# A change to a kernel

A Trainium2 kernel in raw Bass. Each change is traced through the code before it is run; then its result is given, and at the end why.

## The inputs

From the reference program:

~~~python
D_MODEL = 2048
BATCH = 1
SEQ = 512
DEPTH = 2
DEC_BATCH = 8
DEC_SEQ = 1
PAST_LEN = 512
PAGE_SIZE = 128
N_A = DEPTH // 2
N_B = DEPTH - N_A
D_POOL = D_MODEL
POOL_WINDOWS = (2, 4, 8, 16)
N_POOL_GROUPS = len(POOL_WINDOWS)
POOL_GROUP = D_POOL // N_POOL_GROUPS
POOL_BUF = max(POOL_WINDOWS) - 1
HEAD_DIM = 128
N_HEADS = D_MODEL // HEAD_DIM
N_KV = 4
GROUP_REP = N_HEADS // N_KV
D_ATT = N_HEADS * HEAD_DIM
D_KV = N_KV * HEAD_DIM
N_BRANCH = 3
CMP_LEN = 32
CMP_STRIDE = 16
SLC_BLOCK = 64
N_SEL = 8
WINDOW = 512
N_BUCKETS = 32
MAX_DISTANCE = 128
Q_BLOCK = 32
RMS_EPS = 1e-6
SCALE = HEAD_DIM ** -0.5
NEG_INF = -1e30
FORCE_SCORE = 1e9
kernel_name = 'yoco_pool_nsa_decode_step'
~~~

The reference program's inputs, by name, type and shape:

~~~text
x_prompt: float32 [1, 512, 2048]
x_sample: float32 [8, 1, 2048]
state_pool: float32 [1, 8, 15, 2048]
cache_k_cmp: float32 [40, 128, 4, 128]
cache_v_cmp: float32 [40, 128, 4, 128]
cache_k_slc: float32 [40, 128, 4, 128]
cache_v_slc: float32 [40, 128, 4, 128]
state_k_win: float32 [8, 512, 4, 128]
state_v_win: float32 [8, 512, 4, 128]
page_table: int32 [8, 4]
c_prompt: float32 [1, 2048]
c_sample: float32 [8, 2048]
g_norm: float32 [2, 2048]
w_ada: float32 [2, 2048, 6144]
b_ada: float32 [2, 6144]
w_in_a: float32 [1, 2048, 4096]
w_grp: float32 [1, 4, 512, 512]
pool_scale: float32 [1, 2048]
w_out_a: float32 [1, 2048, 2048]
g_kv: float32 [2048]
w_kv: float32 [2048, 3072]
pe_k: float32 [32, 128]
w_ck1: float32 [4096, 128]
w_ck2: float32 [128, 128]
pe_v: float32 [32, 128]
w_cv1: float32 [4096, 128]
w_cv2: float32 [128, 128]
rel_bias: float32 [32, 16]
w_in_b: float32 [1, 2048, 8240]
w_out_b: float32 [1, 2048, 2048]
g_final: float32 [2048]
~~~

## The kernel

This version passes the check below. Parts that the changes do not touch are left out, as marked.

~~~python
from contextlib import ExitStack
import numpy as np
import concourse.bass as bass
from concourse import mybir
F32 = mybir.dt.float32
F32R = mybir.dt.float32r
I32 = mybir.dt.int32
ALU = mybir.AluOpType
ACT = mybir.ActivationFunctionType
AX = mybir.AxisListType
P = 128
DM = 2048
KT = DM // P
TP, TS = 512, 8
T = TP + TS
HT = T // 2
NT = TP // P
ML = 48
NC = 9
NH, NKV, REP, HD = 16, 4, 4, 128
NBR = 3
PB = 15
WINDOWS = (2, 4, 8, 16)
NCMP = 31
CL, CS_ = 32, 16
NPG = 4
GLEN = 1025
SCALE = float(HD) ** -0.5
EPS = 1e-6
NEG = -1e30
C_ID, C_ONE, C_RSUM, C_CNT, C_SELP, C_SEL19, C_OVL, C_IOTA, C_VIS, C_EPS, C_MSK, C_ROW = 0, 128, 256, 384, 448, 480, 489, 498, 505, 506, 507, 571
NCONST = 571 + 8
def shape_constants():
    c = np.zeros((P, NCONST), np.float32)
    c[:, C_ID:C_ID + P] = np.eye(P)
    c[:, C_ONE:C_ONE + P] = 1.0
    row = np.arange(P)
    same = (row[:, None] // 4) == (row[None, :] // 4)
    c[:, C_RSUM:C_RSUM + P] = same
    for g, w in enumerate(WINDOWS):
        c[:, C_CNT + 16 * g:C_CNT + 16 * g + 16] = 1.0 / np.minimum(np.arange(16) + 1, w)
        for b in range(TS):
            for t in range(PB):
                c[b * PB + t, C_SELP + 8 * g + b] = float(t >= PB + 1 - w)
    for j in range(NC):
        c[j, C_SEL19 + j] = c[NC + j, C_SEL19 + j] = 1.0
    c[2 * NC, C_SEL19:C_SEL19 + NC] = 1.0
    for g in range(NKV):
        for n in range(NCMP):
            for j in range(9):
                o = min(16 * n + 32, 64 * j + 64) - max(16 * n, 64 * j)
                c[g * NCMP + n, C_OVL + j] = max(o, 0) / CL
    c[:, C_IOTA:C_IOTA + 7] = np.arange(1, 8)
    c[:, C_VIS] = row >= CL - 1
    c[:, C_EPS] = EPS
    c[:, C_MSK:C_MSK + 64] = np.eye(8).reshape(1, 64)
    c[:, C_ROW:C_ROW + TS] = (row[:, None] % 32) // 4 == np.arange(TS)[None, :]
    return c
def bucket_onehots():
    d = np.arange(512, -513, -1)
    df = np.maximum(d, 16).astype(np.float32)
    large = 16 + (np.log(df / np.float32(16)) / np.float32(np.log(128 / 16)) * np.float32(16)).astype(np.int32)
    bucket = np.where(d < 16, np.maximum(d, 0), np.minimum(large, 31))
    bucket = np.where(d < 0, 32, bucket)
    fall = (np.arange(33)[:, None] == bucket[None, :]).astype(np.float32)
    return np.concatenate([fall, fall[:, ::-1]], axis=1)
def wait(eng, sem, value):
    if not (isinstance(value, int) and value <= 0):
        eng.wait_ge(sem, value)
class Own:
    def __init__(self, eng, sem):
        self.eng, self.sem, self.base, self.n = eng, sem, 0, 0
    def __call__(self, ins):
        self.n += 1
        ins.then_inc(self.sem, 1)
        self.eng.wait_ge(self.sem, self.base + self.n)
    def turn(self, i, body):
        if isinstance(i, int) and i == 0:
            self.start = self.base + self.n
            self.base, self.n = self.start, 0
            body(i)
            self.per = self.n
            self.base, self.n = self.start + self.per, 0
        else:
            self.base, self.n = self.start + i * self.per, 0
            body(i)
            assert self.n == self.per
# ... lines 88 to 103 left out
def build(nc, ins, outs):
# ... lines 105 to 107 left out
    with ExitStack() as ctx:
        def sem(name):
            return ctx.enter_context(nc.semaphore(name))
# ... lines 111 to 113 left out
        cursor = [BASE]
        def place(name, shape, dt=F32):
            n = int(np.prod(shape[1:])) * 4
            t = nc.alloc_sbuf_tensor_at(name, list(shape), dt, offset=cursor[0])
            cursor[0] += (n + 31) // 32 * 32
            return t
# ... lines 120 to 122 left out
        CON = place("consts", [P, NCONST])
# ... lines 124 to 128 left out
        HH = place("h_hi", [P, KT, T], F32R)
        HL = place("h_lo", [P, KT, T], F32R)
        h_end = y_at = cursor[0]
        Y = place("y", [P, KT, T])
        x_at = cursor[0]
        X = place("x", [P, KT, T])
        c_at = cursor[0]
        END = 229368
        cursor[0] = h_at
# ... lines 138 to 144 left out
        assert cursor[0] <= h_end
        cursor[0] = y_at
# ... lines 147 to 150 left out
        SQ0 = [place(f"squares_x{i}", [P, T]) for i in range(2)]
        assert cursor[0] <= x_at
        cursor[0] = c_at
        HI += [place(f"w_hi{i}", [P, 4, 256], F32R) for i in range(2, 4)]
        LO += [place(f"w_lo{i}", [P, 4, 256], F32R) for i in range(2, 4)]
        cursor[0] = c_at
        SQ = [place(f"squares{i}", [P, T]) for i in range(2)]
        TN = [place(f"normed{i}", [P, T]) for i in range(2)]
        HF = [place(f"h_full{i}", [P, T]) for i in range(3)]
        RMS = nc.alloc_sbuf_tensor_at("rms", [P, T], F32, offset=cursor[0] - T * 4)
        c_norm_end = cursor[0]
        RSTD = nc.alloc_sbuf_tensor_at("rstd", [P, T], F32, offset=(END - 2112) // 32 * 32)
        c_top = (END - 2112) // 32 * 32
        assert cursor[0] <= c_top
        cursor[0] = c_at
        PHI = [place("pooled_hi0", [P, 4, T], F32R)]
        PLO = [place("pooled_lo0", [P, 4, T], F32R)]
        PHI += [place("pooled_hi1", [P, 4, T], F32R)]
        PLO += [place("pooled_lo1", [P, 4, T], F32R)]
        assert cursor[0] <= END, cursor[0]
        cursor[0] = c_at + 2 * 4 * T * 4
# ... lines 172 to 174 left out
        assert cursor[0] <= END, cursor[0]
        UT = nc.alloc_sbuf_tensor_at("u_rows", [23, DM], F32, offset=c_at)
        cursor[0] = c_at
        cursor[0] = c_at + 2 * T * 4
        RT = [place(f"resid_tmp{i}", [P, TS]) for i in range(2)]
        ZS = nc.alloc_sbuf_tensor_at("z_pool", [P, KT, T], F32, offset=x_at)
        cursor[0] = c_norm_end
        KS = place("k_slc_T", [P, NKV, T])
        KW = place("k_win_T", [P, NKV, T])
        KCP = place("kc_prompt_T", [P, NKV * NCMP])
        KCS = place("kc_sample_T", [P, TS, NKV * NCMP])
        assert cursor[0] <= c_top, (cursor[0], c_top)
        keep_end = cursor[0]
        VCS = nc.alloc_sbuf_tensor_at("vc_sample", [NKV * NCMP, TS, P], F32, offset=c_at)
        cursor[0] = y_at
        KCF = place("k_cmp_T", [P, NKV, T])
        VCF = place("v_cmp_T", [P, NKV, T])
        VF = place("v_T", [P, NKV, T])
        TM = [place(f"token_rows{i}", [P, 512]) for i in range(4)]
        assert cursor[0] <= x_at
        cursor[0] = h_at
        W1 = [place(f"w_c1_{i}", [P, CL, P]) for i in range(2)]
        PG = [place(f"pages{i}", [P, NPG, 512]) for i in range(2)]
# ... lines 198 to 210 stand in the diff
        VG = place("v_group", [P, 2, NT, P])
        BH = place("bias_heads", [P, 2, 512])
        ZB = place("z_silu", [P, NBR, 2, T])
        TMP = place("o_times_z", [P, TP])
        assert cursor[0] <= c_at
        cursor[0] = c_at + TS * P * 4
        QS = place("q_heads", [P, 2, TP])
        BC = place("bias_cmp", [NCMP, 2, TP])
        VCG = place("vc_group", [NCMP, P])
        GT = place("gate_rows", [P, NT, 48])
        assert cursor[0] <= c_norm_end, (cursor[0], c_norm_end)
        cursor[0] = keep_end
        SZD = place("z_silu_sample", [P, NBR, NH, TS])
        QD = place("q_sample", [P, NH, TS])
        STAT = place("row_stats", [P, 16])
        GF = nc.alloc_sbuf_tensor_at("gates_T", [48, T], F32, offset=y_at)
        assert cursor[0] <= END, cursor[0]
        cursor[0] = h_at
        cursor[0] = h_at
        QPAD = [place(f"q_one_sample{i}", [P, NKV, 32]) for i in range(2)]
# ... lines 231 to 249 left out
        assert cursor[0] <= h_at + 2 * CL * P * 4, cursor[0] - h_at
        cursor[0] = x_at
# ... lines 252 to 255 left out
        assert cursor[0] <= c_at
        cursor[0] = y_at
        cursor[0] = h_at
        YN = [place(f"y_rows{i}", [P, DM]) for i in range(5)]
        assert cursor[0] <= h_end
# ... lines 261 to 263 left out
        S = [bank(f"work{i}") for i in range(3)]
        O = bank("out_acc")
# ... lines 266 to 268 left out
        x_scr = dram("x_scr", (P, KT * T))
# ... lines 270 to 273 left out
        ident = CON[:, C_ID:C_ID + P]
        ones = CON[:, C_ONE:C_ONE + P]
# ... lines 276 to 288 left out
        s_te = sem("setup_copied")
# ... lines 290 to 305 left out
        hfs_ready = sem("h_full_samples_ready")
        hhi_ready = sem("h_hi_ready")
        h_ready = sem("h_ready")
        s_sp = sem("state_rows_in")
        s_ut = sem("u_turned")
        s_ute = sem("u_rows_ready")
        s_uo = sem("u_rows_out")
        s_ps = sem("prefix_sums")
        s_pooled = sem("pooled_ready")
        s_pooled_s = sem("pooled_samples_ready")
        s_x0 = sem("x_first_out")
        s_x1 = sem("x_first_back")
        s_ph = sem("pooled_hi_ready")
        s_pl = sem("pooled_split")
        kv_copied = sem("kv_tiles_copied")
        kv_tr = sem("kv_turned")
        tm_ready = sem("token_rows_ready")
        tm_out = [sem(f"token_rows_out{i}") for i in range(4)]
        s_copy = sem("states_copied")
        s_cw = sem("small_compress_weights_in")
        s_cw1 = sem("compress_weights_in")
        s_pt = sem("page_table_in")
        s_pe = sem("pe_turned")
        s_pee = sem("pe_copied")
        s_pg = [sem(f"pages_in{i}") for i in range(4)]
        ctr = sem("pages_turned")
        ctre = [sem(f"pages_turned_copied{i}") for i in range(2)]
        cw1 = sem("hidden_done")
        csr = sem("hidden_silu_done")
        cw2 = sem("compressed_done")
        cout = sem("compressed_copied")
        s_vcp = sem("vc_prompt_out")
        s_xs = sem("x_spilled")
        g_tr = sem("gates_turned")
        gt_ready = sem("gate_rows_ready")
        s_gd = sem("gates_sample_out")
        hd_in = sem("head_data_in")
        q_ready = sem("q_ready")
        z_ready = sem("z_ready")
        a_done = sem("scores_done")
        negm = sem("max_ready")
        e_done = sem("exp_done")
        r_ready = sem("row_factor_ready")
        p_ready = sem("probs_ready")
        b_done = sem("probs_turned")
        pt_ready = sem("probs_T_ready")
        pt2_ready = sem("probs_T_rest_ready")
        c_done = sem("values_done")
# ... lines 354 to 376 left out
        def halves(ap):
            return [ap[:, 0:HT], ap[:, HT:T]]
        def dyn(t, i, n=1):
            return t[:, bass.ds(i, n)] if not isinstance(i, int) else t[:, i:i + n]
        def flat(ap):
            return ap.rearrange("p a n -> p (a n)")
        def cols(w, j, at, n=256):
# ... lines 384 to 390 left out
        def _(sp):
# ... lines 392 to 424 left out
            def pages(b):
                for kv, cache in enumerate((A["cache_k_cmp"], A["cache_v_cmp"])):
                    page_loads(kv, b, ctr, 4 * (2 * b + kv) - 4, cache)
                    if isinstance(b, int) and b == 0:
                        w = A["w_c" + "kv"[kv] + "1"]
                        sp.dma_start(W1[kv][:, :, :], w.rearrange("(l p) n -> p l n", p=P)).then_inc(s_cw1, 16)
# ... lines 431 to 471 left out
                    sp.wait_ge(yn_ready[n % 2], n // 2 + 1)
                rows = P if t < NT else TS
                dst = y_prompt[0, t * P:(t + 1) * P] if t < NT else y_sample[:, 0]
                sp.dma_start(dst, YN[t][0:rows, :]).then_inc(yn_out, 16)
            sp.wait_ge(yn_out, 80)
        @block.gpsimd
        def _(pool):
            o = Own(pool, own["pool"])
            pool.dma_start(CON[:, :], A["consts"]).then_inc(s_con, 16)
            pool.dma_start(CROW[0:1, :], A["c_prompt"]).then_inc(s_rows, 16)
            pool.dma_start(CROW[1:NC, :], A["c_sample"]).then_inc(s_rows, 16)
            for v, src in enumerate((A["g_norm"][0:1], A["g_norm"][1:2], A["g_kv"].rearrange("(o n) -> o n", o=1),
                                     A["g_final"].rearrange("(o n) -> o n", o=1), A["pool_scale"])):
                pool.dma_start(VEC[KT * v:KT * v + KT, :], src.rearrange("o (k p) -> (o k) p", p=P)).then_inc(s_rows, 16)
            pool.dma_start(RELA[0:32, :], A["rel_bias"]).then_inc(s_rel, 16)
            pool.dma_start(ONEH[:, :], A["onehots"]).then_inc(s_rel, 16)
            pool.dma_start(PTAB[:, :], A["page_table"].rearrange("b n -> (b n)").rearrange("(o n) -> o n", o=1)).then_inc(s_pt, 16)
            nc.gpsimd.memset(CST[:, :, :].bitcast(F32), 0.0).then_inc(s_cz, 1)
            for t in range(5):
                if t >= 2:
# ... lines 492 to 499 stand in the diff
            pool.wait_ge(s_gscr, 16)
            def b_rows(l):
                def body(i):
                    for s in range(2):
                        p = 2 * i + s + 24 * l
                        wait(pool, tr_done, p - 1)
                        b = A["b_ada"][l:l + 1]
                        at = (2 * i + s) * 256
                        b = b[:, bass.ds(at, 256)] if not isinstance(at, int) else b[:, at:at + 256]
                        pool.dma_start(MROW[18:19, s, :], b).then_inc(s_brow[s], 16)
                return body
            for l in range(2):
                looped(pool, o, 12, b_rows(l))
            def apply(a):
                l = (0, None, 1)[a]
                for k in range(KT):
                    pool.wait_ge(tn_ready, KT * a + k + 1)
                    wait(pool, h_ready, KT * a + k - 2)
                    tn, hf = TN[k % 2][:, TP:T], HF[k % 3][:, TP:T]
                    o(nc.gpsimd.tensor_tensor(hf, tn, AMOD[:, l, k, 1:NC], ALU.mult))
# ... lines 520 to 525 stand in the diff
                pool.wait_ge(w_used, 4 * Q_U + n + 1)
                if n < NH // 4:
                    pool.dma_start(b_scr[4 * n:4 * n + 4], bass.AP(tensor=g_scr.tensor, offset=4 * n * 2 * GLEN + P,
                                                                   ap=[[2 * GLEN, 4], [-1, P], [1, 512]])).then_inc(s_bscr, 16)
                else:
                    c, b = divmod(n - NH // 4, TS)
                    pool.dma_start((k_win_s, v_win_s)[c][b, 0:TP - 1], A[("state_k_win", "state_v_win")[c]][b, 1:TP]).then_inc(s_copy, 16)
            pool.wait_ge(s_ute, 4)
            pool.dma_start(pool_p[0, 0], UT[0:PB, :]).then_inc(s_uo, 16)
            pool.dma_start(pool_s[0][:, PB - 1, :], UT[PB:PB + TS, :]).then_inc(s_uo, 16)
            for i in range(2):
                o(nc.gpsimd.memset(PAD[i][:, 0:16], 0.0))
            for g, w in enumerate(WINDOWS):
                for k in range(4 * g, 4 * g + 4):
                    u = Y[:, k, 0:TP]
                    o(nc.gpsimd.tensor_tensor(PAD[0][:, 17:16 + TP], u[:, 1:TP], u[:, 0:TP - 1], ALU.add))
                    o(nc.gpsimd.tensor_copy(PAD[0][:, 16:17], u[:, 0:1]))
                    src, step = 0, 2
                    while step < w:
                        o(nc.gpsimd.tensor_tensor(PAD[1 - src][:, 16:16 + TP], PAD[src][:, 16:16 + TP], PAD[src][:, 16 - step:16 + TP - step], ALU.add))
                        src, step = 1 - src, 2 * step
                    s_ = PAD[src]
                    o(nc.gpsimd.tensor_tensor(s_[:, 16:32], s_[:, 16:32], CON[:, C_CNT + 16 * g:C_CNT + 16 * g + 16], ALU.mult))
                    o(nc.gpsimd.tensor_scalar(s_[:, 32:16 + TP], s_[:, 32:16 + TP], 1.0 / w, None, ALU.mult))
                    last = nc.gpsimd.tensor_tensor(u, s_[:, 16:16 + TP], u, ALU.subtract)
                    if k < 4 * g + 3:
                        o(last)
                last.then_inc(s_pooled, 1)
                pool.wait_ge(s_pooled, g + 1)
            pool.wait_ge(acc_free, 2 * D_OA)
            pool.wait_ge(s_x0, 16)
            pool.dma_start(flat(X[:, :, :]), x_scr).then_inc(s_x1, 16)
            for g in range(NKV):
                for b in range(TS):
                    r = 32 * g + 4 * b
                    pool.dma_start(bd_scr[r:r + 4, :], g_scr[4 * g:4 * g + 4, 0:513]).then_inc(s_bds, 16)
                    pool.dma_start(bcd_scr[r:r + 4, :], g_scr[4 * g:4 * g + 4, 31:31 + 16 * NCMP:16],
                                   allow_slow_non_contiguous=True).then_inc(s_bds, 16)
            def kv_rows(i):
                for t in range(5):
                    n = 5 * i + t
                    pool.wait_ge(tm_ready, n + 1)
# ... lines 568 to 580 stand in the diff
            pool.wait_ge(tn_ready, 3 * KT)
            pool.dma_start(x_scr, flat(X[:, :, :])).then_inc(s_xs, 16)
            pool.wait_ge(acc_free, 2 * (D_G + 1))
            for br in range(NBR):
                for g in range(NKV):
                    pool.dma_start(bass.AP(tensor=gd_scr.tensor, offset=br * P + g * 32, ap=[[1, REP], [4, TS]]),
                                   GF[br * NH + g * REP:br * NH + g * REP + REP, TP:T],
                                   allow_slow_non_contiguous=True).then_inc(s_gd, 16)
            pool.wait_ge(s_gd, 16 * 12)
            pool.wait_ge(s_xs, 16)
            pool.wait_ge(s_vcp, 16)
            pool.wait_ge(s_bscr, 16 * (1 + NH // 4))
            for s in range(4):
                pool.wait_ge(tm_out[s], 16 * len([n for n in range(30) if n % 4 == s]))
            def head_loads(i):
                wait(pool, c_done, 6 * i)
                g = i // 2
                gd = lambda w: w.rearrange("(t p) (g d) -> g p t d", p=P, d=P)
                for br, v in enumerate((kv_out_p[3], kv_out_p[5])):
                    src = gd(v)
                    src = src[bass.ds(g, 1)] if not isinstance(g, int) else src[g:g + 1]
# ... lines 602 to 627 left out
            pool.dma_start(GD[:, :], bass.AP(tensor=gd_scr.tensor, offset=0, ap=[[1, P], [P, NBR]]),
# ... lines 629 to 632 left out
            for br in range(2):
                def queries(i, br=br):
                    for s in range(4):
# ... lines 636 to 638 left out
                        mk = CON[:, bass.ds(b * 8 + C_MSK, 8)] if not isinstance(b, int) else CON[:, C_MSK + 8 * b:C_MSK + 8 * b + 8]
# ... lines 640 to 646 left out
            for br in range(2):
                def probs(i, br=br):
                    for s in range(4):
                        b = 4 * i + s
                        wait(pool, pv, 8 * br + b - 1)
                        mk = CON[:, bass.ds(b * 8 + C_MSK, 8)] if not isinstance(b, int) else CON[:, C_MSK + 8 * b:C_MSK + 8 * b + 8]
# ... lines 653 to 657 left out
            pool.dma_start(flat(X[:, :, :]), x_scr).then_inc(s_xb, 16)
# ... lines 659 to 661 left out
        def _(act):
# ... lines 663 to 669 left out
            act.wait_ge(s_te, 2)
# ... lines 671 to 676 left out
            def square(r, k, slot):
# ... lines 678 to 680 left out
                nc.scalar.activation((SQ if r else SQ0)[slot][:, :], dyn(X, k).rearrange("p o t -> p (o t)"), ACT.Square).then_inc(sq_ready, 1)
# ... lines 682 to 684 left out
            def rms(r):
                act.wait_ge(sq_used, KT * (r + 1))
                bank, to = (S, RMS) if r else ((O, S[2]), RSTD)
                for half in range(2):
                    last = nc.scalar.activation(to[:, half * HT:(half + 1) * HT], bank[half][:, 0:HT], ACT.Sqrt,
                                                scale=1.0 / DM, bias=CON[:, C_EPS:C_EPS + 1])
# ... lines 691 to 706 left out
            act.wait_ge(s_te, 22)
# ... lines 708 to 712 left out
            def apply(a):
                l = (0, None, 1, None)[a]
                for k in range(KT + 1):
                    if k < KT:
                        act.wait_ge(tn_ready, KT * a + k + 1)
                        if a == 3:
                            nc.scalar.activation(X[:, k, :], TN[k % 2][:, :], ACT.Copy, scale=vec(3, k)).then_inc(hf_ready, 1)
# ... lines 720 to 722 left out
                        wait(act, h_ready, KT * a + k - 2)
# ... lines 724 to 758 left out
            act.wait_ge(s_x0, 16)
# ... lines 760 to 802 left out
            for i, dst in enumerate((KCF, VCF, KS, VF, KW, VF)):
                if i == 5:
                    act.wait_ge(kv_tr, 20)
                def kv_pair(pp, i=i, dst=dst):
                    q, d = Q_KV + 2 * i + pp, D_KV + 2 * i + pp
                    for qq, j in ahead(q):
                        hi(qq, j)
                    for mm in range(2):
                        dense_tile(q, d, mm)
                        for half in range(2):
                            to = dyn(dst, 2 * pp + mm)[:, :, half * HT:(half + 1) * HT].rearrange("p o t -> p (o t)")
                            last = nc.scalar.activation(to, D[2 * mm + half][:, 0:HT], ACT.Copy)
                        last.then_inc(acc_free, 1)
                looped(act, o, 2, kv_pair)
            def hidden(n, kv, base):
                act.wait_ge(cw1, n + 1)
                if base:
                    act.wait_ge(cw2, n - 1)
                nc.scalar.activation(CSIL2[kv][:, :], S[2][:, 0:NKV * NCMP], ACT.Silu, bias=PEC[:, kv:kv + 1]).then_inc(csr, 1)
            def pages_out(n, slot, used=None):
                if used is None:
                    wait(act, cw1, n - 1)
                else:
                    act.wait_ge(dsc, used)
                for g in (1, 3):
# ... lines 828 to 834 stand in the diff
                        pages_out(2 * b + kv + 1, 1 - kv)
                    hidden(2 * b + kv, kv, not (isinstance(b, int) and b == 0))
            looped(act, o, TS, hiddens, 1, 1)
            for kv in range(2):
                hidden(16 + kv, kv, True)
            act.wait_ge(cw2, 18)
            apply(2)
            for q, j in ahead(Q_G):
                hi(q, j)
            act.wait_ge(w_used, 4 * (Q_G + 1))
            for half in range(2):
                last = nc.scalar.activation(GF[:, half * HT:(half + 1) * HT], D[half][0:48, 0:HT], ACT.Sigmoid)
            last.then_inc(acc_free, 2)
            def exps(n, u):
                act.wait_ge(negm, n + 1)
                if u < 2:
                    nc.scalar.activation(PR[:, 0:NT * NCMP], PR[:, 0:NT * NCMP], ACT.Exp).then_inc(e_done, 1)
                else:
                    at = 0
                    for t in range(NT):
# ... lines 855 to 919 left out
        def _(dve):
# ... lines 921 to 927 left out
            V.tensor_copy(VECT[:, :], S[0][:, 0:80]).then_inc(s_te, 1)
            dve.wait_ge(s_t, 2)
            V.tensor_copy(flat(CTF[:, :, :]), S[1][:, 0:KT * NC]).then_inc(s_te, 1)
            dve.wait_ge(s_cs, 1)
            V.tensor_tensor(CST[:, :, NC:2 * NC], CTF[:, :, :], CST[:, :, 0:NC].bitcast(F32), ALU.subtract).then_inc(s_cs, 1)
            for t in range(5):
                n = P if t < NT else TS
                for k4 in range(4):
                    dve.wait_ge(s_t, 2 + 4 * t + k4 + 1)
                    V.tensor_copy(X[:, 4 * k4:4 * k4 + 4, t * P:t * P + n],
                                  S[k4 % 2][:, :].rearrange("p (k t) -> p k t", k=4)[:, :, 0:n]).then_inc(s_te, 1)
            for n in range(6):
# ... lines 940 to 942 left out
                V.tensor_copy(GROW[:, at:at + w], S[n % 2][0:NH, 0:w]).then_inc(s_te, 1)
# ... lines 944 to 983 left out
            def apply(a):
                for k in range(KT + 2):
                    if k < KT:
# ... lines 987 to 990 left out
                        V.tensor_tensor(TN[k % 2][:, :], X[:, k, :], RSTD[:, :], ALU.mult).then_inc(tn_ready, 1)
                    if a == 3 and k in (7, 11, 15, 17):
                        y_rows({7: 0, 11: 1, 15: 2, 17: 3}[k])
                    if k >= 2 and a < 3:
                        dve.wait_ge(hhi_ready, KT * a + k - 1)
                        V.tensor_tensor(HL[:, k - 2, :], HF[(k - 2) % 3][:, :], HH[:, k - 2, :].bitcast(F32), ALU.subtract).then_inc(h_ready, 1)
# ... lines 997 to 1007 left out
            for g, w in enumerate(WINDOWS):
                us = Y[:, 4 * g:4 * g + 4, TP:T]
                ps = O[:, 32 * g:32 * g + 32].rearrange("p (k b) -> p k b", k=4)
# ... lines 1011 to 1043 left out
            def resid(l, q0, d0):
                def body(i):
# ... lines 1046 to 1048 left out
                    for mm in range(2):
# ... lines 1050 to 1054 left out
                        x = dyn(X, m).rearrange("p o t -> p (o t)")
# ... lines 1056 to 1061 left out
                        V.tensor_tensor(x[:, TP:T], x[:, TP:T], RT[mm][:, :], ALU.add).then_inc(acc_free, 1)
# ... lines 1063 to 1067 left out
            for i, src in enumerate((KCF, VCF, KS, VF, KW, VF)):
                los(Q_KV + 2 * i, 2)
                for t in range(5):
                    n = 5 * i + t
                    rows = P if t < NT else TS
                    dve.wait_ge(kv_tr, n + 1)
                    if n >= 4:
                        dve.wait_ge(tm_out[n % 4], 16 * (n // 4))
                    V.tensor_copy(TM[n % 4][0:rows, :], S[n % 2][0:rows, :]).then_inc(tm_ready, 1)
            for kv in range(2):
                dve.wait_ge(s_pe, kv + 1)
                V.tensor_copy(PET[kv][:, :], S[kv][:, 0:CL]).then_inc(s_pee, 1)
            def compress_out(n, kv, b):
                dve.wait_ge(cw2, n + 1)
                if kv == 0:
                    dst = dyn(KCS, b).rearrange("p o n -> p (o n)")
                    V.tensor_copy(dst, O[:, 0:NKV * NCMP]).then_inc(cout, 1)
                else:
                    dst = VCS[:, bass.ds(b, 1), :] if not isinstance(b, int) else VCS[:, b:b + 1, :]
                    V.tensor_copy(dst.rearrange("p o n -> p (o n)"), O[0:NKV * NCMP, 0:P]).then_inc(cout, 1)
            def pages_out(n, slot, used=None):
                if used is None:
                    wait(dve, cw1, n - 1)
                else:
                    dve.wait_ge(dsc, used)
                for g in (0, 2):
                    dve.wait_ge(ctr, 4 * n + g + 1)
# ... lines 1095 to 1101 stand in the diff
                        pages_out(2 * b + kv + 1, 1 - kv)
                    if kv == 0 and not (isinstance(b, int) and b == 0):
                        compress_out(2 * b - 1, 1, b - 1)
                    if kv == 1:
                        compress_out(2 * b, 0, b)
            looped(dve, o, TS, compress, 1, 1)
            compress_out(15, 1, 7)
            dve.wait_ge(cw2, 17)
            V.tensor_copy(KCP[:, :], O[:, 0:NKV * NCMP]).then_inc(cout, 1)
            dve.wait_ge(cw2, 18)
            V.tensor_copy(flat(VCP[:, :, :]), O[0:NCMP, :]).then_inc(cout, 1)
            apply(2)
            for q, j in ahead(Q_G):
                lo(q, j)
            dve.wait_ge(g_tr, 1)
            V.tensor_copy(flat(GT[:, :, :]), S[0][:, 0:NT * 48]).then_inc(gt_ready, 1)
            dve.wait_ge(gt_ready, 1)
            dve.wait_ge(s_xs, 16)
            W_AT = [0, 1, 3, 6]
            def softmax(i, u):
                n, br, hh = 6 * i + u, u // 2, u % 2
# ... lines 1123 to 1126 left out
                if u < 2:
                    sc = S[0][:, 0:NT * NCMP].rearrange("p (t n) -> p t n", n=NCMP)
                    pr = PR[:, 0:NT * NCMP].rearrange("p (t n) -> p t n", n=NCMP)
                    o(V.tensor_reduce(STAT[:, 0:4], sc, AX.X, ALU.max))
# ... lines 1131 to 1141 left out
            def factor(i, u):
                n, br, hh = 6 * i + u, u // 2, u % 2
                dve.wait_ge(e_done, n + 1)
                if u < 2:
                    o(V.tensor_reduce(STAT[:, 4:8], PR[:, 0:NT * NCMP].rearrange("p (t n) -> p t n", n=NCMP), AX.X, ALU.add))
# ... lines 1147 to 1150 left out
                if u < 2:
                    o(mul)
                    mul = V.tensor_tensor(STAT[:, 8:9], STAT[:, 8:9], CON[:, C_VIS:C_VIS + 1], ALU.mult)
# ... lines 1154 to 1160 left out
            def values(i, u):
# ... lines 1162 to 1165 left out
                if br == 0:
                    V.tensor_tensor(y, O[:, :], ZB[:, br, hh, 0:TP], ALU.mult).then_inc(o_used, 1)
                else:
                    V.tensor_tensor(TMP[:, :], O[:, :], ZB[:, br, hh, 0:TP], ALU.mult).then_inc(o_used, 1)
# ... lines 1170 to 1193 left out
            o(V.tensor_reduce(SST[:, 0:1], SC[:, :], AX.X, ALU.max))
# ... lines 1195 to 1210 left out
            o(V.tensor_reduce(SST[:, 12:13], DRP[:, 0, :], AX.X, ALU.min))
            o(V.tensor_scalar(DRP[:, 1, :], DRP[:, 0, :], SST[:, 12:13], None, ALU.is_equal))
            o(V.tensor_tensor(DRP[:, 1, :], DRP[:, 1, :], CON[:, C_IOTA:C_IOTA + 7], ALU.mult))
            o(V.tensor_reduce(SST[:, 13:14], DRP[:, 1, :], AX.X, ALU.max))
            o(V.tensor_scalar(DRP[:, 2, :], DRP[:, 1, :], SST[:, 13:14], NEG, ALU.is_equal, ALU.mult))
            for br in range(2):
# ... lines 1217 to 1223 left out
                o(V.tensor_reduce(SST[:, 1 + br:2 + br], SD[br][:, :], AX.X, ALU.max))
                V.tensor_scalar(SST[:, 1 + br:2 + br], SST[:, 1 + br:2 + br], -1.0, None, ALU.mult).then_inc(sd_step, 1)
            for br in range(2):
# ... lines 1227 to 1230 left out
                V.tensor_scalar(PNEW[br][:, :], CON[:, C_ROW:C_ROW + TS], SD[br][:, 512:513], None, ALU.mult).then_inc(sd_ev, 1)
            for br in range(2):
                dve.wait_ge(sd_pe, 7)
                V.tensor_copy(flat(PTD[br][:, :, :]), S[br][:, :])
                V.tensor_copy(PTN[:, br, :], S[2][0:TS, P * br:P * br + P]).then_inc(sd_ev, 1)
            dve.wait_ge(sd_pe, 8)
            V.tensor_copy(OD[0][:, :, :].rearrange("p b h -> p (b h)"), O[:, 0:P]).then_inc(sd_ev, 1)
# ... lines 1238 to 1245 left out
            yd = Y[:, :, TP:T]
# ... lines 1247 to 1261 left out
        def _(pe):
            o = Own(pe, own["pe"])
            mm_, tr = nc.tensor.matmul, nc.tensor.transpose
            pe.wait_ge(s_con, 16)
            pe.wait_ge(s_rows, 16 * 7)
            tr(S[0][:, 0:80], VEC[:, :], ident[0:80, 0:80]).then_inc(s_t, 1)
            pe.wait_ge(s_csil, 1)
            for k in range(KT):
                last = tr(S[1][:, NC * k:NC * k + NC], CSIL[:, P * k:P * k + P], ident[0:NC, 0:NC])
            last.then_inc(s_t, 1)
            for t in range(5):
                rows = P if t < NT else TS
                pe.wait_ge(s_x[t % 2], 16 * (t // 2 + 1))
                for k4 in range(4):
                    pe.wait_ge(s_te, 4 * t + k4 + 1)
                    for k in range(4):
                        at = (4 * k4 + k) * P
                        last = tr(S[k4 % 2][:, P * k:P * k + rows], XN[t % 2][0:rows, at:at + P], ident[0:rows, 0:rows])
# ... lines 1280 to 1282 left out
            for n in range(6):
                pe.wait_ge(s_te, 21 + n)
                at = (n // 3) * GLEN + (n % 3) * 512
                w = min(512, GLEN - (n % 3) * 512)
                mm_(S[n % 2][0:NH, 0:w], RELA[:, :], ONEH[:, at:at + w], start=True, stop=True).then_inc(s_t, 1)
            pe.wait_ge(s_te, 28)
            pe.wait_ge(s_cs, 2)
            def turn_rows(p, i, s, l):
# ... lines 1291 to 1293 left out
                for h in range(2):
                    last = mm_(S[s][:, NC * h:NC * h + NC], MROW[0:19, s, P * h:P * h + P],
                               CON[0:19, C_SEL19:C_SEL19 + NC], start=True, stop=True)
                last.then_inc(tr_done, 1)
            def stat(r, k, par):
                pe.wait_ge(sq_ready, KT * r + k + 1)
                first, end = isinstance(k, int) and k == 0, isinstance(k, int) and k == KT - 1
                for half in range(2):
                    last = mm_(((S if r else (O, S[2]))[half])[:, 0:HT], ones, (SQ if r else SQ0)[par][:, half * HT:(half + 1) * HT], start=first, stop=end)
                last.then_inc(sq_used, 1)
            def ada(l, i0=0, stats=False):
                def body(i):
                    i = i + i0
                    for s in range(2):
                        p = 2 * i + s + 24 * l
                        wait(pe, mr_ready, p - 1)
                        for j in range(4):
                            pe.wait_ge(lo_ready, 4 * p + j + 1)
                            for kk in range(4):
                                k = 4 * j + kk
                                mm_(D[s][:, 0:256], CST[:, k, :], HI[j][:, kk, :], start=(k == 0), stop=False)
                                last = mm_(D[s][:, 0:256], CST[:, k, :], LO[j][:, kk, :], start=False, stop=(k == KT - 1))
# ... lines 1316 to 1325 left out
            def products(out, slot, kk, mm, hi_src, lo_src, k, first, end, n=P):
                cols_ = slice(mm * P, mm * P + n)
                for part, src in ((HI, hi_src), (HI, lo_src), (LO, hi_src)):
                    for half in range(2):
                        last = mm_(out[half][0:n, 0:HT], part[slot][:, kk, cols_], src[:, k, half * HT:(half + 1) * HT],
# ... lines 1331 to 1349 left out
            pairs(Q_U, D_U, 8, (h_ready, 0))
            pe.wait_ge(acc_free, 16)
            pe.wait_ge(rms_ready, 1)
            for k4 in range(4):
                if k4 >= 2:
                    pe.wait_ge(s_ute, k4 - 1)
                for k in range(4):
                    last = tr(S[k4 % 2][0:23, P * k:P * k + P], Y[:, 4 * k4 + k, TP - PB:T], ident)
                last.then_inc(s_ut, 1)
            pe.wait_ge(s_sp, 16)
            for k in range(KT):
                last = mm_(O[:, 8 * k:8 * k + 8], SPN[:, P * k:P * k + P], CON[0:TS * PB, C_SELP + 8 * (k // 4):C_SELP + 8 * (k // 4) + 8],
# ... lines 1362 to 1387 left out
            for i, src in enumerate((KCF, VCF, KS, VF, KW, VF)):
                pairs(Q_KV + 2 * i, D_KV + 2 * i, 2, (h_ready, KT) if i == 0 else None)
# ... lines 1390 to 1392 left out
                for t in range(5):
# ... lines 1394 to 1397 left out
                    for g in range(NKV):
                        last = tr(S[n % 2][0:rows, P * g:P * g + P], src[:, g, t * P:t * P + rows], ident)
                    last.then_inc(kv_tr, 1)
            pe.wait_ge(s_cw, 16 * 4)
            pe.wait_ge(tm_ready, 30)
            for kv in range(2):
                tr(S[kv][:, 0:CL], PE_[kv][:, :], ident[0:CL, 0:CL]).then_inc(s_pe, 1)
            def turn_pages(n, slot):
                for g in range(NKV):
                    wait(pe, ctre[g % 2], 2 * n + g // 2)
                    for t in range(NPG):
                        last = tr(S[g % 2][:, P * t:P * t + P], PG[slot][:, t, P * g:P * g + P], ident)
                    last.then_inc(ctr, 1)
            def hidden(n, kv, src, peeled=False):
                wait(pe, csr, n)
                for l in range(CL):
                    at = [src[:, :, l:l + 16 * (NCMP - 1) + 1:16]]
                    last = mm_(S[2][:, 0:NKV * NCMP], W1[kv][:, l, :], at[0], start=(l == 0), stop=(l == CL - 1))
                last.then_inc(cw1, 1)
            def second(n, kv, prompt=False):
                pe.wait_ge(csr, n + 1)
                wait(pe, cout, n)
                if kv == 0:
                    last = mm_(O[:, 0:NKV * NCMP], W2[0][:, :], CSIL2[0][:, :], start=True, stop=True)
                elif not prompt:
                    last = mm_(O[0:NKV * NCMP, 0:P], CSIL2[1][:, :], W2[1][:, :], start=True, stop=True)
                else:
                    for g in range(NKV):
                        last = mm_(O[0:NCMP, P * g:P * g + P], CSIL2[1][:, NCMP * g:NCMP * g + NCMP], W2[1][:, :], start=True, stop=True)
                last.then_inc(cw2, 1)
            pe.wait_ge(s_pee, 2)
# ... lines 1429 to 1439 stand in the diff
                    if not (isinstance(b, int) and n == 15):
                        pe.wait_ge(s_pg[1 - kv], 64 * (b + 1 + kv))
                        turn_pages(n + 1, 1 - kv)
                    for c in ctre:
                        pe.wait_ge(c, 2 * n + 2)
                    hidden(n, kv, RT_T[kv])
                    if not (isinstance(b, int) and n == 0):
                        second(n - 1, 1 - kv)
            looped(pe, o, TS, compress, 1, 1)
            hidden(16, 0, KCF)
            second(15, 1)
            hidden(17, 1, VCF)
            second(16, 0, True)
            second(17, 1, True)
            for j in range(4):
                pe.wait_ge(lo_ready, 4 * Q_G + j + 1)
                pe.wait_ge(h_ready, 2 * KT + 4 * (j + 1))
                for kk in range(4):
                    last = products(D[0:2], j % 2, kk, 0, HH, HL, 4 * j + kk, j == 0 and kk == 0, j == 3 and kk == 3)
                    if j == 3 and kk == 2:
# ... lines 1460 to 1463 left out
            for t in range(NT):
                last = tr(S[0][:, 48 * t:48 * t + 48], GF[:, P * t:P * t + P], ident[0:48, 0:48])
            last.then_inc(g_tr, 1)
            pe.wait_ge(gt_ready, 1)
            def scores(i, u):
# ... lines 1469 to 1477 left out
                if br == 0:
                    at = g * NCMP
                    kc = KCP[:, bass.ds(at, NCMP)] if not isinstance(at, int) else KCP[:, at:at + NCMP]
                    for t in range(NT):
                        out = S[0][:, NCMP * t:NCMP * t + NCMP]
                        mm_(out, BC[:, hh, P * t:P * t + P], ident[0:NCMP, 0:NCMP], start=True, stop=False)
                        last = mm_(out, qs(t), kc, start=False, stop=True)
                else:
# ... lines 1486 to 1488 left out
                    for t in (3, 2, 1, 0):
                        last = mm_(where[t], qs(t), kt_[:, :, 0:P * (t + 1)].rearrange("p o t -> p (o t)"), start=True, stop=True)
                last.then_inc(a_done, 1)
            W_AT = [0, 1, 3, 6]
            def turn(i, u):
                n = 6 * i + u
                pe.wait_ge(p_ready, n + 1)
                if u < 2:
                    for t in range(NT):
                        last = tr(S[0][0:NCMP, P * t:P * t + P], PR[:, NCMP * t:NCMP * t + NCMP], ident)
                else:
                    for b, at, j in ((0, 0, 0), (1, 0, 1), (1, 3, 3), (2, 0, 2)):
                        for t in range(j, NT):
                            c = (at + t - j) * P
                            src = (W_AT[t] + j) * P
                            last = tr(S[b][:, c:c + P], PR[:, src:src + P], ident)
                last.then_inc(b_done, 1)
            def values(i, u):
# ... lines 1507 to 1511 left out
                if br == 0:
                    last = mm_(O[:, :], VCG[:, :], PT[0:NCMP, 0:512], start=True, stop=True)
                else:
                    for j, at in ((0, 0), (1, 512), (2, 1024), (3, 512 + 384)):
                        last = mm_(O[:, P * j:512], VG[:, br - 1, j, :], PT[:, at:at + 512 - P * j], start=(j == 0), stop=(j == 3),
                                   skip_group_check=True)
# ... lines 1518 to 1535 left out
            for b in range(4):
                last = mm_(D[b][:, :], ZERO[:, :], Y[:, 0, 0:512], start=True, stop=(b < 0), skip_group_check=True)
# ... lines 1538 to 1544 left out
            for br in range(2):
                def keys(i, br=br):
                    for s in range(4):
# ... lines 1548 to 1555 left out
                        for g in range(NKV):
                            r = slice(32 * g, 32 * g + 32)
                            q = QPAD[s % 2][:, g, :]
                            mm_(D[br][r, :], q, RT_T[s % 2][:, g, :], start=False, stop=False, skip_group_check=True)
                            last = mm_(D[2][r, br:br + 1], q, KN[s % 2][:, g:g + 1], start=False, stop=False, skip_group_check=True)
                            if br == 0:
                                last = mm_(D[3][r, 0:NCMP], q, KCB[s % 2][:, NCMP * g:NCMP * g + NCMP], start=False, stop=False, skip_group_check=True)
                        last.then_inc(dsc, 1)
                looped(pe, o, 2, keys, 2)
            for b in range(4):
                last = mm_(D[b][:, :], ZERO[:, :], Y[:, 0, 0:512], start=False, stop=True, skip_group_check=True)
            last.then_inc(sd_pe, 1)
            pe.wait_ge(sd_ev, 1)
            tr(S[0][0:NKV * NCMP, 0:P], PX[:, :], ident).then_inc(sd_pe, 1)
            pe.wait_ge(sd_ev, 2)
            mm_(S[1][:, 0:9], PTC[:, :], CON[0:NKV * NCMP, C_OVL:C_OVL + 9], start=True, stop=True).then_inc(sd_pe, 1)
            pe.wait_ge(sd_ev, 3)
            tr(S[0][0:NKV * NCMP, P:2 * P], PX[:, :], ident).then_inc(sd_pe, 1)
            pe.wait_ge(sd_ev, 4)
            mm_(S[2][:, 0:9], CON[:, C_RSUM:C_RSUM + P], IMP[:, :], start=True, stop=True).then_inc(sd_pe, 1)
            for br in range(2):
                pe.wait_ge(sd_ev, 6 + br)
                for t in range(NPG):
                    tr(S[br][:, P * t:P * t + P], SD[br][:, P * t:P * t + P], ident)
                tr(S[2][0:TS, P * br:P * br + P], PNEW[br][:, :], ident).then_inc(sd_pe, 1)
            for b in range(TS):
                last = mm_(O[:, NH * b:NH * b + NH], VCS[:, b, :], PTG[:, :].rearrange("p (g n) -> p g n", g=NKV)[:, :, 4 * b:4 * b + 4],
# ... lines 1583 to 1585 left out
            for br in range(2):
                mm_(D[br][:, 0:P], ZERO[:, :], ident, start=True, stop=False, skip_group_check=True)
                pe.wait_ge(s_vn[br], 16)
                for g in range(NKV):
                    r = slice(32 * g, 32 * g + 32)
                    mm_(D[br][r, 0:P], PTN[:, br, r], VN[br][:, P * g:P * g + P], start=False, stop=False, skip_group_check=True)
                def vals(i, br=br):
                    for s in range(4):
# ... lines 1594 to 1598 left out
                        for t in range(NPG):
                            for g in range(NKV):
                                r = slice(32 * g, 32 * g + 32)
                                last = mm_(D[br][r, 0:P], PPAD[s % 2][:, t, r], PG[s][:, t, P * g:P * g + P],
                                           start=False, stop=False, skip_group_check=True)
                        last.then_inc(pv, 1)
                looped(pe, o, 2, vals)
                mm_(D[br][:, 0:P], ZERO[:, :], ident, start=False, stop=True, skip_group_check=True).then_inc(sd_pe, 1)
            for br in range(2):
                pe.wait_ge(sd_ev, 11 + br)
                last = tr(S[0][:, P * br:P * br + P], ACC[br][:, :], ident)
# ... lines 1610 to 1612 left out
            for k4 in range(4):
                pe.wait_ge(hf_ready, 3 * KT + 4 * (k4 + 1))
                for t in range(5):
# ... lines 1616 to 1618 left out
                    for k in range(4):
                        last = tr(S[n % 2][0:rows, P * k:P * k + P], X[:, 4 * k4 + k, t * P:t * P + rows], ident)
# ... lines 1621 to 1635 left out
~~~

## The check

Each version is built for the chip and then run in the instruction-level simulator with its race detector on. The run must end, and the outputs must be finite and agree with the reference within bounds. A version can fail by a data race, a semaphore race, a deadlock, NaN or inf, wrong values, a read of memory that it has not written, or a refusal by the build. The simulator fills memory that was never written with NaN and refuses most reads of bytes that still belong to an earlier tile.

## Change 1, to the kernel above

~~~diff
--- before.py
+++ after.py
@@ -198,13 +198,14 @@
         RT_T = [place(f"rows_T{i}", [P, NKV, TP]) for i in range(2)]
         CSIL2 = [place(f"c_hidden{i}", [P, NKV * NCMP]) for i in range(2)]
         assert cursor[0] <= h_end, (cursor[0], h_end)
-        cursor[0] = y_at + 2 * NKV * T * 4
+        VCP = nc.alloc_sbuf_tensor_at("vc_prompt", [NCMP, NKV, P], F32, offset=y_at + 2 * NKV * T * 4)
+        cursor[0] = c_at + TS * P * 4
         W2 = [place(f"w_c2_{i}", [P, P]) for i in range(2)]
         PE_ = [place(f"pe{i}", [CL, P]) for i in range(2)]
         PET = [place(f"pe_T{i}", [P, CL]) for i in range(2)]
         PEC = place("pe_term", [P, 2])
-        VCP = place("vc_prompt", [NCMP, NKV, P])
-        assert cursor[0] <= y_at + 3 * NKV * T * 4 + 0
+        PER = place("pe_term_rows", [P, P])
+        assert cursor[0] <= c_norm_end
         cursor[0] = x_at
         PR = place("probs", [P, 1280])
         PT = place("probs_T", [P, 1280])
@@ -492,8 +493,6 @@
                     pool.wait_ge(s_t, 2 + 4 * (t - 1))
                 src = A["x_prompt"][0][t * P:(t + 1) * P] if t < NT else A["x_sample"].rearrange("b s d -> (b s) d")
                 pool.dma_start(XN[t % 2][0:src.shape[0], :], src).then_inc(s_x[t % 2], 16)
-            pool.wait_ge(s_te, 22)
-            pool.dma_start(x_scr, flat(X[:, :, :])).then_inc(s_x0, 16)
             pool.dma_start(SPN[:, :], A["state_pool"][0].rearrange("b t d -> (b t) d")).then_inc(s_sp, 16)
             pool.wait_ge(s_te, 2 + 20 + 6)
             pool.dma_start(g_scr, GROW[:, :]).then_inc(s_gscr, 16)
@@ -520,6 +519,7 @@
                     nc.gpsimd.tensor_tensor(hf, hf, MODT[:, ML * l + k, 1:NC], ALU.add).then_inc(hfs_ready, 1)
             pool.wait_ge(amod, 1)
             apply(0)
+            pool.dma_start(x_scr, flat(X[:, :, :])).then_inc(s_x0, 16)
             pool.dma_start(c_scr, bass.AP(tensor=g_scr.tensor, offset=GLEN + 481, ap=[[2 * GLEN, NH], [-16, NCMP], [1, TP]])).then_inc(s_bscr, 16)
             pool.dma_start(pool_s[0][:, 0:PB - 1, :], A["state_pool"][0][:, 1:PB, :]).then_inc(s_copy, 16)
             for n in range(NH // 4 + 2 * TS):
@@ -568,13 +568,12 @@
                     rows = P if t < NT else TS
                     dst = kv_out_p[i][t * P:(t + 1) * P] if t < NT else kv_out_s[i]
                     pool.dma_start(dst, TM[n % 4][0:rows, :]).then_inc(tm_out[n % 4], 16)
-            for i in range(5):
-                kv_rows(i)
-            kv_rows(5)
-            pool.wait_ge(kv_tr, 30)
+            pool.wait_ge(h_ready, 2 * KT)
             for i, n in enumerate("kv"):
                 pool.dma_start(W2[i][:, :], A[f"w_c{n}2"]).then_inc(s_cw, 16)
                 pool.dma_start(PE_[i][:, :], A[f"pe_{n}"]).then_inc(s_cw, 16)
+            for i in range(6):
+                kv_rows(i)
             pool.wait_ge(cout, 18)
             pool.dma_start(vc_scr, VCP[:, :, :].rearrange("p g d -> p (g d)")).then_inc(s_vcp, 16)
             apply(2)
@@ -828,7 +827,7 @@
                     act.wait_ge(ctr, 4 * n + g + 1)
                     nc.scalar.activation(RT_T[slot][:, g, :], S[1][:, :], ACT.Copy).then_inc(ctre[1], 1)
             pages_out(0, 0)
-            act.wait_ge(s_pee, 3)
+            act.wait_ge(s_pee, 4)
             def hiddens(b):
                 for kv in range(2):
                     if not (isinstance(b, int) and 2 * b + kv == 15):
@@ -1095,7 +1094,11 @@
                     V.tensor_copy(RT_T[slot][:, g, :], S[0][:, :]).then_inc(ctre[0], 1)
             pages_out(0, 0)
             dve.wait_ge(s_pe, 3)
-            V.tensor_copy(PEC[:, :], O[:, 0:2]).then_inc(s_pee, 1)
+            for r in (0, 32, 64, 96):
+                last = V.tensor_copy(PER[r:r + 1, :], O[r:r + 1, 0:P])
+            last.then_inc(s_pee, 1)
+            dve.wait_ge(s_pe, 4)
+            V.tensor_copy(PEC[:, :], S[2][:, 0:2]).then_inc(s_pee, 1)
             def compress(b):
                 for kv in range(2):
                     if not (isinstance(b, int) and 2 * b + kv == 15):
@@ -1429,11 +1432,19 @@
             pe.wait_ge(s_pg[0], 64)
             turn_pages(0, 0)
             pe.wait_ge(s_cw1, 16 * 2)
-            for kv in range(2):
-                for l in range(CL):
-                    last = mm_(O[:, kv:kv + 1], W1[kv][:, l, :], PET[kv][:, l:l + 1], start=(l == 0), stop=(l == CL - 1))
+            for l in range(CL):
+                for kv in range(2):
+                    r = 64 * kv + 32 * (l % 2)
+                    last = mm_(O[r:r + 1, 0:P], PET[kv][:, l:l + 1], W1[kv][:, l, :], start=(l < 2), stop=(l >= CL - 2),
+                               skip_group_check=True, tile_position=(0, r))
             last.then_inc(s_pe, 1)
             pe.wait_ge(s_pee, 3)
+            for kv in range(2):
+                for r in (64 * kv, 64 * kv + 32):
+                    last = mm_(S[2][:, kv:kv + 1], PER[r:r + 1, :], ident[r:r + 1, r:r + 1], start=(r == 64 * kv), stop=(r > 64 * kv),
+                               tile_position=(r, 0))
+            last.then_inc(s_pe, 1)
+            pe.wait_ge(s_pee, 4)
             def compress(b):
                 for kv in range(2):
                     n = 2 * b + kv
~~~

### Trace

1. Hunks in order.
 - Layout: VCP gets a fixed offset at y_at + 2*NKV*T*4. W2, PE_, PET, PEC and a new PER [128,128] move to c_at + 4096.
 - Pool setup: the s_te ≥ 22 wait and the X → x_scr DMA are removed there, and the DMA returns after `apply(0)`.
 - Pool kv part: `kv_tr` ≥ 30 is replaced by `h_ready` ≥ 32, and the W2/PE_ loads go ahead of all six `kv_rows`.
 - Act: the s_pee threshold goes from 3 to 4.
 - DVE: four row copies O → PER, then S[2] → PEC.
 - PE: the PE term is computed as rows in O at partitions 0, 32, 64, 96, then four K=1 matmuls into S[2][:,0:2].

2. Layout bytes relative to c_at, with T*4 = 2080. SQ takes 0–4160, TN0 4160–6240, TN1 6240–8320, HF 8320–14560, and c_norm_end is 14560. W2 takes 4096–5120, PE_ 5120–6144, PET 6144–6400, PEC 6400–6432, PER 6432–6944. The assertion holds. VCS occupies 0–4096, so it ends where W2 begins.

3. Do the early W2/PE_ DMAs overwrite live TN or SQ data? Pool waits `h_ready` ≥ 32. Its 32nd increment is the HL subtract for k=15 of apply(1), which reads HF and HH, both derived from TN. All TN reads of that apply are behind it, and the SQ reads precede RSTD through `sq_used`. RT at 4160–4224 serves the first residual before apply(1), and the other residual comes much later. This closes.

4. Does anything overwrite W2, PEC or PER while still used? The next TN writes are in DVE `apply(2)`, after `dve.wait_ge(cw2, 18)`. `second(17)` reads W2[1] and needs csr 18, so the last Silu with PEC is also finished. QS and its neighbours come later still.

5. VCP now covers the first 2048 bytes of VF's slot. Its only write follows cw2 18. PE issued that work after `tm_ready` ≥ 30, itself behind `kv_tr` 30, so VF reads have ended. The pool store waits cout 18 and the later `s_vcp` wait is unchanged.

6. x_scr. The X copies raise s_te to 22, and pool still waits `2 + 20 + 6` = 28 before the moved DMA. `apply(0)` reads X without changing it. Act waits s_x0 ≥ 16 before the following section, and pool waits s_x0 before reloading X. Pool `apply(0)` needs tn_ready and h_ready from the first normalisation, not that act section, so no printed cycle forms. SPN's load now lacks the s_te 22 wait. SPN's placement line is left out, so no fault is shown there.

7. Semaphores. s_pe goes 1, 2 (PET transposes), 3 (O rows), 4 (S[2] columns). s_pee goes 1, 2 (PET copies), 3 (PER), 4 (PEC). PE waits 3 before reading PER and 4 before compress; DVE waits s_pe 3 then 4; act waits 4 before reading PEC. Each semaphore has one incrementing engine. The first three PER copies have no increment, but the Trainium skill, "PSUM — Partial Sum Buffer", describes the VectorE queue as strict FIFO, and the increment sits on the fourth real copy. s_cw still totals 64, with `pe.wait_ge(s_cw, 16 * 4)` before the PE_ transposes. DVE needs tm_out only from n=4, after pool starts kv_rows, and the small loads wait for nothing from that phase. No deadlock appears.

8. First new matmul group. l=0: kv=0 gives r=0 and kv=1 gives r=64, with start. l=1: r=32 and r=96, start. l=16: r=0 and 64, accumulate. l=30 and 31 stop all four. Each quadrant receives one start, so no start clears another group's bits. Operands have K=128, M=1, N=128 in fp32; output starts match tile_position (0, r). These are different column tiles over the full rows, for which one bank with disjoint partitions is allowed.

9. DVE copies rows 0, 32, 64, 96 of O into PER, one partition each, SBUF output, one PSUM input. Only these four PER rows are written and only these are read. O is next used in `second`, behind csr.

10. Second group, in order:
 - r=0: PER[0:1,:] × ident[0,0] → S[2][:,0:1], start, row tile 0.
 - r=32: → S[2][:,0:1], stop, row tile 32.
 - r=64: → S[2][:,1:2], start, row tile 64.
 - r=96: → S[2][:,1:2], stop, row tile 96.
 The identity scalars are 1. In strict sequence the values are right: column 0 is the even plus odd sum of kv=0, column 1 that of kv=1, and the start at r=64 clears bits but not column 0's data.

11. Does anything make that sequence strict? The four matmuls stand back to back with no wait between them, and only the last increments s_pe. Each has K=1 at its own row group and M=128, so all write the same bank across all four quadrants. The Trainium skill, "PSUM — Partial Sum Buffer", states that different row tiles may not access one bank at the same time and that software must synchronise them, with silently wrong sums measured at 1–2 columns. Queue order is therefore not enough. The r=0 and r=32 pair even add into the same elements of S[2][:,0].

12. Could the earlier code's quadrant slices show this is safe? Those of `D[br][r, :]` with `QPAD` vary the output partitions and keep K=128, so they are column tiles. They do not cover distinct row tiles.

13. Forecast. Placement, spill order, counts and arithmetic close. The remaining fault is the unordered set of row-tile writes to bank S[2], expected to be reported as a PSUM bank conflict. A simulator that runs matmuls in issue order without a row-tile rule would give correct values, which leaves substantial uncertainty.

Verdict before the run: it fails with a data race (chance of passing: 47 in 100).

### Result

The version failed with a data race.

~~~text
PsumBankConflict: PSUM bank conflict (core 0): PE WRITE(work2) and the earlier PE WRITE(work2) both use PSUM bank 6, partitions 0-31, and nothing orders them: the earlier instruction is PE instruction #9330 and engine PE is only synchronized with PE instructions through #9329. PSUM collision: two Tensor Engine matmuls from different row tiles (stationary operands at SBUF partitions 0 and 32, tiling mode 32x128) write the same PSUM bank quadrant (partitions 0-127 and 0-127) without ordering. The PE array runs different row tiles of one tiling mode concurrently; on trn2 this is NRT error 1004 (PSUM_COLLISION) at 4 or more fp32 columns per matmul and silently wrong sums at 1-2 columns.
Prior Instruction I-12994 :  PE Matmult wait:S[pe_copied]>=3 out=[dt.float32@work2_set:[[512, 128], [1, 1]]] in=[dt.float32@consts_57_set:[[579, 1], [1, 1]], dt.float32@pe_term_rows_136_set:[[128, 1], [1, 128]]] start_tensor_calc=True stop_tensor_calc=False tile_size=(32, 128) tile_position=(0, 0) 
Current Instruction I-12995 :  PE Matmult out=[dt.float32@work2_set:[[512, 128], [1, 1]]] in=[dt.float32@consts_57_set+18560:[[579, 1], [1, 1]], dt.float32@pe_term_rows_136_set+4096:[[128, 1], [1, 128]]] start_tensor_calc=False stop_tensor_calc=True tile_size=(32, 128) tile_position=(32, 0) 
~~~

## Trying a fix

Step 11 found this fault. PE instructions I-12994 and I-12995 are its r=0 and r=32 products into `work2`, the bank of `S[2]`. A repair must make each row-tile matmul finish before the next; `s_pe` can count all four, raising DVE's final count from 4 to 7.

~~~diff
--- before.py
+++ after.py
@@ -1098,5 +1098,5 @@
                 last = V.tensor_copy(PER[r:r + 1, :], O[r:r + 1, 0:P])
             last.then_inc(s_pee, 1)
-            dve.wait_ge(s_pe, 4)
+            dve.wait_ge(s_pe, 7)
             V.tensor_copy(PEC[:, :], S[2][:, 0:2]).then_inc(s_pee, 1)
             def compress(b):
@@ -1442,7 +1442,7 @@
             for kv in range(2):
                 for r in (64 * kv, 64 * kv + 32):
-                    last = mm_(S[2][:, kv:kv + 1], PER[r:r + 1, :], ident[r:r + 1, r:r + 1], start=(r == 64 * kv), stop=(r > 64 * kv),
-                               tile_position=(r, 0))
-            last.then_inc(s_pe, 1)
+                    mm_(S[2][:, kv:kv + 1], PER[r:r + 1, :], ident[r:r + 1, r:r + 1], start=(r == 64 * kv), stop=(r > 64 * kv),
+                        tile_position=(r, 0)).then_inc(s_pe, 1)
+                    pe.wait_ge(s_pe, 4 + r // 32)
             pe.wait_ge(s_pee, 4)
             def compress(b):
~~~

The four products raise `s_pe` to 4, 5, 6 and 7, and PE waits for each count before issuing the next, so no two row tiles overlap. DVE copies both columns only at 7. Every later increment is ordered after the wait before it, so no count races, and no wait forms a cycle. The remaining risk is a fault after this point that the stop hid, such as reuse of the moved buffers or the PE-term values. Chance of passing: 80 in 100.

The patched version passed the check.

The pass confirms that the four row-tile products no longer meet in their bank, and that the rest of the change holds in the simulator; the patched version was not run on a chip. The patch cures the fault and gives up only the overlap of those products. PE's wait for 7 is spare: `pe.wait_ge(s_pee, 4)` already follows DVE's wait for 7. No hunk was tested alone. The sentence "A repair must make each row-tile matmul finish before the next" was too strong: products of different row tiles written to different banks would not meet either, with each pair's partial sums added afterwards.

## Why change 1 failed

The deciding rule is in the message and in the Trainium skill's "PSUM — Partial Sum Buffer": different row tiles may not write one bank quadrant at once, and software must order them. Before the change, each product into `O[:, kv:kv + 1]` had K=128, so all shared one row tile. A chip would be exposed too: each matmul writes one fp32 column, where the page reports silently wrong sums at 1-2 columns. This kernel was not run on one.

The trace in hindsight. The forecast was right, and by the real cause. Step 11 decided it. Step 12 rightly set the `D[br][r, :]` code apart, since it moves the output partitions and keeps K=128.

Step 6 left SPN's placement open on left-out lines. The patched version keeps that load as the change left it and passed, which settles it for the simulator only. Step 13's doubt, that the simulator might have no row-tile rule, is settled by the message. Step 8's view that the four column tiles in O are allowed fits the patched version, which keeps them.

To carry over. When a change adds matmuls of one tiling mode with fewer than 128 contraction rows at different start partitions, check whether their outputs share a PSUM bank and quadrant; if so, issue order on the Tensor engine does not order them.
